# A change to a kernel

A Trainium2 kernel in raw Bass. Each change is traced through the code before it is run; then its result is given, and at the end why.

## The inputs

From the reference program:

~~~python
D_MODEL = 2048
BATCH = 1
SEQ = 512
DEPTH = 2
DEC_BATCH = 8
DEC_SEQ = 8
PAST_LEN = 2048
PAGE_SIZE = 128
A_HEADS = 16
A_KV_HEADS = 2
A_GROUP = A_HEADS // A_KV_HEADS
A_HEAD_DIM = 64
A_WIDTH = A_HEADS * A_HEAD_DIM
A_KV_WIDTH = A_KV_HEADS * A_HEAD_DIM
WINDOW = 128
CHUNK = 128
B_GROUPS = 4
B_WIDTH = D_MODEL - A_WIDTH
B_GROUP_DIM = B_WIDTH // B_GROUPS
EVEN_IN = 2 * A_WIDTH + 2 * A_KV_WIDTH + 3 * B_WIDTH
EVEN_OUT = A_WIDTH + B_WIDTH
R_HEADS = 8
R_KEY_DIM = D_MODEL // R_HEADS
R_VAL_DIM = 2 * R_KEY_DIM
R_K_WIDTH = R_HEADS * R_KEY_DIM
R_V_WIDTH = R_HEADS * R_VAL_DIM
R_CHUNK = 128
RET_IN = 2 * R_K_WIDTH + 2 * R_V_WIDTH
MEM_LEN = 256
X_HEADS = 4
X_HEAD_DIM = 128
X_WIDTH = X_HEADS * X_HEAD_DIM
N_ATTN_LAYERS = (DEPTH + 1) // 2
N_RET_LAYERS = DEPTH // 2
EPS = 1e-6
NEG_INF = -1e30
F32 = jnp.float32
kernel_name = 'hybrid_swa_gmlp_retention_step'
_drawn_inputs = setup_inputs
def setup_inputs(seed: int = 0) -> dict:
    key = jax.random.key(seed)
    ks = iter(jax.random.split(key, 32))
    def nrm(shape, scale):
        return scale * jax.random.normal(next(ks), shape, F32)
    na, nr = N_ATTN_LAYERS, N_RET_LAYERS
    return {
        'x_prompt': nrm((BATCH, SEQ, D_MODEL), 1.0),
        'x_sample': nrm((DEC_BATCH, DEC_SEQ, D_MODEL), 1.0),
        'cache_win_k': nrm((na, DEC_BATCH, WINDOW, A_KV_HEADS, A_HEAD_DIM), 1.0),
        'cache_win_v': nrm((na, DEC_BATCH, WINDOW, A_KV_HEADS, A_HEAD_DIM), 1.0),
        'state_ret': nrm((nr, DEC_BATCH, R_HEADS, R_KEY_DIM, R_VAL_DIM), 0.3),
        'cache_mem_k': nrm((DEPTH, DEC_BATCH, MEM_LEN, X_HEADS, X_HEAD_DIM), 1.0),
        'cache_mem_v': nrm((DEPTH, DEC_BATCH, MEM_LEN, X_HEADS, X_HEAD_DIM), 1.0),
        'mem_prompt': nrm((BATCH, MEM_LEN, D_MODEL), 1.0),
        'norm_mix': 1.0 + nrm((DEPTH, D_MODEL), 0.02),
        'w_in_even': nrm((na, D_MODEL, EVEN_IN), D_MODEL ** -0.5),
        'attn_sinks': nrm((na, A_HEADS), 1.0),
        'w_spatial': nrm((na, B_GROUPS, CHUNK, CHUNK), CHUNK ** -0.5),
        'b_spatial': 1.0 + nrm((na, B_GROUPS, CHUNK), 0.1),
        'norm_v_g': 1.0 + nrm((na, B_WIDTH), 0.02),
        'norm_v_b': nrm((na, B_WIDTH), 0.02),
        'w_out_even': nrm((na, EVEN_OUT, D_MODEL), EVEN_OUT ** -0.5),
        'w_in_ret': nrm((nr, D_MODEL, RET_IN), D_MODEL ** -0.5),
        'w_out_ret': nrm((nr, R_V_WIDTH, D_MODEL), R_V_WIDTH ** -0.5),
        'norm_cross': 1.0 + nrm((DEPTH, D_MODEL), 0.02),
        'norm_mem': 1.0 + nrm((DEPTH, D_MODEL), 0.02),
        'w_xq': nrm((DEPTH, D_MODEL, X_WIDTH), D_MODEL ** -0.5),
        'w_xk': nrm((DEPTH, D_MODEL, X_WIDTH), D_MODEL ** -0.5),
        'w_xv': nrm((DEPTH, D_MODEL, X_WIDTH), D_MODEL ** -0.5),
        'w_xo': nrm((DEPTH, X_WIDTH, D_MODEL), X_WIDTH ** -0.5),
        'norm_final': 1.0 + nrm((D_MODEL,), 0.02),
    }
def setup_inputs(seed=0):
    import zlib
    import numpy as np
    out = dict(_drawn_inputs(seed))
    spreads = {}
    factors = {'norm_v_g': 2.741,
     'norm_v_b': 2.874,
     'norm_cross': 8.0,
     'norm_mem': 2.803,
     'norm_final': 2.838}
    for name, (base, spread) in spreads.items():
        noise = np.random.default_rng([zlib.crc32(name.encode()), seed]).standard_normal(out[name].shape)
        drawn = base * np.exp(spread * noise) if base else spread * noise
        out[name] = __import__('jax').numpy.asarray(drawn.astype(out[name].dtype))
    for name, factor in factors.items():
        out[name] = (out[name] * factor).astype(out[name].dtype)
    return out
~~~

## The kernel

This version passes the check below. Parts that the changes do not touch are left out, as marked.

~~~python
from contextlib import ExitStack
import numpy as np
import concourse.bass as bass
from concourse import mybir
F32 = mybir.dt.float32
F32R = mybir.dt.float32r
ALU = mybir.AluOpType
ACT = mybir.ActivationFunctionType
AXX = mybir.AxisListType.X
P = 128
D = 2048
KT = D // P
SEQ = 512
DEC_B, DEC_T = 8, 8
NS = DEC_B * DEC_T
NT = SEQ // P
AH, AD, AG = 16, 64, 8
AW = AH * AD
WIN = 128
BW = D - AW
BG = 4
EVEN_IN = 2 * AW + 2 * 128 + 3 * BW
RH, RK, RV = 8, 256, 512
XH, XD, MEM = 4, 128, 256
XW = XH * XD
EPS = 1e-6
CW = 512
GK = 2
GPC = KT // GK
RING = 4
PT = NT + 1
# ... lines 32 to 82 left out
class Lin:
    def __init__(self, c, k=0, i=0):
        self.c, self.k, self.i = c, k, i
    def at(self, d=0):
        return self.c + d + (self.k * self.i if self.k else 0)
    def quarter(self, d=0):
        return (self.c + d) // RING + ((self.k // RING) * self.i if self.k else 0)
class BankPlan:
    def __init__(self):
        self.uses, self.fulls, self.where = [0] * 8, [0] * 8, {}
    def add(self, stage, names, trips=1):
# ... lines 94 to 104 left out
def acc_uses(tag, tiles):
    return [((tag, t), t, t != tiles[-1]) for t in tiles]
ALL = list(range(NT + 1))
E_POINTS = [(2, "qT"), (6, "Kb"), (10, "Ss"), (17, "pTs"), (25, "PVs")] + \
# ... lines 109 to 114 stand in the diff
    [(5 + 9 * c, f"U{c}0") for c in range(NT)] + [(7 + 9 * c, f"U{c}1") for c in range(NT)] + \
    [(p, f"W{b}0") for b, p in enumerate((3, 8, 12, 17, 21, 26, 30, 35))] + \
    [(p + 1, f"W{b}1") for b, p in enumerate((3, 8, 12, 17, 21, 26, 30, 35))]
RC_DRAINS = [(p + 3 if n[0] == "O" else p, n) for p, n in RC_POINTS]
RA_POINTS = [(4, "M00"), (8, "M01"), (12, "M02"), (18, "M10"), (22, "M11"), (26, "M12")]
RZ_POINTS = [(2 + 3 * n, name) for n, (_, name) in enumerate(RA_POINTS)]
# ... lines 121 to 124 left out
def make_plan():
    plan = BankPlan()
    plan.groups = {}
    plan.xt, plan.st = {}, {}
    state = Bag()
    state.g, state.xt, state.st, state.hi = 0, 0, 0, 0
    def weights(stage, chunks):
        plan.groups[stage] = state.g
        state.g += GPC * chunks
    def xt(stage, batches):
        plan.xt[stage] = state.xt
# ... lines 136 to 139 left out
    plan.hi = {}
    def highs(stage, n):
        plan.hi[stage] = state.hi
        state.hi += n
    def sqrt(stage, n):
        plan.st[stage] = state.st
        state.st += n
# ... lines 147 to 149 left out
    for c in range(4):
        plan.add("mem", acc_uses(c, [2 * (c // 2), 2 * (c // 2) + 1]))
    sqrt("n0", 1)
    xt("n0", 18)
    weights("even", 11)
    plan.add("kvq", [(n, b, s) for c in range(3) for n, b, s in acc_uses(c, ALL)])
# ... lines 156 to 163 stand in the diff
    weights("eout", 4)
    plan.add("eout", acc_uses("acc", ALL), trips=4)
    for layer in range(2):
        s = f"x{layer}"
        sqrt(s, 1)
# ... lines 169 to 198 left out
    plan.total = state.g
    return plan
PLAN = make_plan()
def build(nc, I, O, consts, rdec_d, zmask_d, x_scratch, mix_scratch):
    plan = PLAN
    with ExitStack() as ctx:
# ... lines 205 to 215 left out
        stat = sb("stat", [P, 96])
        bn = sb("bn", [P, 12])
# ... lines 218 to 222 left out
        def C(name, rows=P):
            o, w = COFF[name]
            return cst[0:rows, o:o + w]
# ... lines 226 to 239 left out
        X = R2[:, 0:5 * D].rearrange("p (t n) -> p t n", n=D)
        Z = R1[:, 0:5 * D].rearrange("p (t n) -> p t n", n=D)
        xg = Z
        c = Carve(R2, 5 * D)
        gbc, _, diag = c.take(D), c.take(512), c.take(NT + 1, P)
# ... lines 245 to 248 left out
        KV, SG = c.take(5, 256), c.take(5, AW)
        qst, qT, kT = c.take(NT, P), c.take(SEQ), c.take(SEQ + NS)
        S = c.take(2, 260)
        pT, qTs, oTs = c.take(4, P), c.take(DEC_B, 64), c.take(AG, NS)
        qs, kTs, Kraw, Vraw = c.take(64), c.take(WIN + NS), c.take(P), c.take(P)
        Ss, pTs = c.take(196), c.take(2 * P)
        wsT, wsTs = c.take(BG, P), c.take(BG, NS)
        bs, bss, sinkb, sinkr = c.take(BG), c.take(BG), c.take(AH), c.take(1)
# ... lines 257 to 263 stand in the diff
        Px, cpT, Ox, Sb = c.take(XH, MEM), c.take(8, P), c.take(XW), c.take(CW)
        c = Carve(R2, 5 * D)
        KVb = c.take(3, 2, XW)
        Vb = [qc[:, 0:2], qc[:, 2:4], Vm, KVb[:, 0], KVb[:, 1], KVb[:, 2],
# ... lines 268 to 284 left out
        squares_done, var_ready, std_ready = sem("squares_done"), sem("var_ready"), sem("std_ready")
        xn_ready, xt_hi_ready, stat_zero = sem("xn_ready"), sem("xt_hi_ready"), sem("stat_zero")
# ... lines 287 to 292 left out
        kb_in, vn_ready, small_in, ln_in = sem("kb_in"), sem("vn_ready"), sem("small_in"), sem("ln_in")
        ws_zeroed, ws_ready, sg_ready = sem("ws_zeroed"), sem("ws_ready"), sem("sg_ready")
# ... lines 295 to 298 left out
        v_in = [sem(f"values_in{b}") for b in range(DEC_B)]
# ... lines 300 to 305 left out
        def is_free(stage, name, i=0):
            b, n, _ = use(stage, name, i)
            return free[b], n + 1
        def is_full(stage, name, i=0):
            b, _, m = use(stage, name, i)
            return full[b], m + 1
        def is_drained(stage, name, i=0):
            b, n, _ = use(stage, name, i)
            return free[b], n + 2
        def was_full(stage, name, i=0):
# ... lines 316 to 328 left out
        def rows(t):
            return P if t < NT else NS
        block = ctx.enter_context(nc.Block())
        @block.sync
        def _(sp):
            def group(L, g, w, k0, col, width=CW):
                if not (L.k == 0 and L.c + g < RING):
                    sp.wait_ge(lo_ready, L.at(g - RING + 1))
                src = w.rearrange("(k p) n -> p k n", p=P)[:, k0:k0 + GK, bass.ds(col, width)]
                sp.dma_start(raw[:, g % RING, :, 0:width], src).then_inc(raw_loaded[g % RING], 16)
            def chunk(L, w, col, width=CW, k0=0):
                for g in range(GPC):
                    group(L, g, w, k0 + GK * g, col, width)
# ... lines 342 to 362 left out
            def chunk_a(L, h):
                for g in range(GPC):
                    sp.wait_ge(lo_ready, L.at(g - RING + 1))
                    for n, loaded in enumerate((raw_loaded, keys_loaded)):
                        src = wr.rearrange("(k p) n -> p k n", p=P)[:, GK * g:GK * g + GK, bass.ds(n * RH * RK + RK * h, RK)]
# ... lines 368 to 380 left out
            for t in ALL:
# ... lines 382 to 385 left out
                dst = O.y_prompt[0, t * P:(t + 1) * P, :] if t < NT else O.y_sample.rearrange("b t d -> (b t) d")
# ... lines 387 to 398 left out
        def _(pe):
# ... lines 400 to 430 left out
            def xt_tile(stage, t, at, src):
                per, m = (4, P) if t < NT else (8, NS)
                for q in range(KT // per):
                    pe.wait_ge(*is_free(stage, ("xt", at + q)))
                    bk = bank_of(stage, ("xt", at + q))
                    for k in range(per):
                        mm = tp(bk[:, k * m:(k + 1) * m], src[0:m, (q * per + k) * P:(q * per + k + 1) * P], m)
                    mm.then_inc(FULL(stage, ("xt", at + q)), 1)
# ... lines 439 to 447 left out
            def norm(stage, first_xn):
                for t in ALL:
                    pe.wait_ge(xn_ready, first_xn + t + 1)
                    norm_tile(stage, 4 * t, xg[:, t], diag[:, t], rows(t))
# ... lines 452 to 484 left out
            pe.wait_ge(ws_ready, 1)
# ... lines 486 to 490 left out
            def window_step(stage, j, i, name):
                pe.wait_ge(*is_free(stage, name, i))
                bk = bank_of(stage, name)
                kind = name.rstrip("0123")
# ... lines 495 to 507 left out
                elif kind == "QK":
                    ks = 0 if b else P
                    for kv in range(2):
                        if kv:
                            pe.drain()
# ... lines 513 to 538 left out
            def window_steps(stage, j, i, step):
                for point, name in E_POINTS:
                    if point == step:
                        window_step(stage, j, i, name)
            for pair in range(4):
                stage = f"pair{pair}"
# ... lines 545 to 551 stand in the diff
                            pe.wait_ge(*is_free("mixv", (t, q)))
                            bk = bank_of("mixv", (t, q))
                            for g in (2 * q, 2 * q + 1):
                                lhs = wsT[:, g] if t < NT else wsTs[0:NS, g]
                                mm = pe.matmul(bk[0:rows(t), (g % 2) * 256:(g % 2) * 256 + 256], lhs,
                                               Z[0:rows(t), t, AW + 256 * g:AW + 256 * g + 256], start=True, stop=True)
# ... lines 558 to 768 left out
            L = base + GPC + 3 * GPC * h
# ... lines 770 to 776 left out
            for half in range(2):
                L = plan.groups["rout"] + 4 * GPC * half
# ... lines 779 to 783 left out
        def _(act):
# ... lines 785 to 795 left out
            def chunk(L, groups=GPC, g0=0, between=None, evac=None):
                for g in range(groups):
                    if between:
                        between(range(PT * g, PT * (g + 1)))
                    if evac and g == groups - 1:
                        evac()
                    hi(L, g0 + g + RING)
            def copy(dst, src, **kw):
                return act.activation(dst, src, ACT.Copy, **kw)
            def xt_hi(stage, n, t, q):
                act.wait_ge(*is_full(stage, ("xt", n)))
                bk = bank_of(stage, ("xt", n))
                if t < NT:
                    dst = xh[:, 4 * q:4 * q + 4, t * P:(t + 1) * P]
                    src = bk[:, :].rearrange("p (k n) -> p k n", n=P)
                else:
                    dst = xs[:, 8 * q:8 * q + 8, 0:NS]
                    src = bk[:, :].rearrange("p (k n) -> p k n", n=NS)
# ... lines 814 to 820 left out
            def squares(src, tiles, junk):
                for t in tiles:
                    r = rows(t)
                    act.drain()
                    act.activation(junk[0:r, :], src[0:r, t], ACT.Square, accum_out=sq[0:r, t, 0:1]).then_inc(squares_done, 1)
            def chunk_squares(stage, tag, i, n):
                for t in ALL:
# ... lines 828 to 831 left out
                    act.drain()
            def sqrt(n, cols):
                act.wait_ge(var_ready, n + 1)
                act.activation(stat[:, 16:16 + cols], stat[:, 8:8 + cols], ACT.Sqrt).then_inc(std_ready, 1)
            def load_gain(g, xn_before):
                if xn_before:
                    act.wait_ge(xn_ready, xn_before)
                act.dma_start(gbc, g.partition_broadcast(P)).then_inc(g_in, 16)
            def load_x(scratch):
                for t in range(NT):
                    src = x_scratch[t * P:(t + 1) * P, :] if scratch else I.x_prompt[0, t * P:(t + 1) * P, :]
                    act.dma_start(X[:, t], src).then_inc(x_in, 16)
                src = x_scratch[SEQ:SEQ + NS, :] if scratch else I.x_sample.rearrange("b t d -> (b t) d")
                act.dma_start(X[0:NS, NT], src).then_inc(x_in, 16)
            act.dma_start(cst[:, :], consts).then_inc(consts_in, 16)
            for m in range(2):
                act.dma_start(memX[:, m], I.mem_prompt[0, m * P:(m + 1) * P, :]).then_inc(mem_in, 16)
# ... lines 849 to 867 left out
            def mem_evac(ch):
                l = ch // 2
                if ch >= 2:
                    act.wait_ge(mem_stored[ch % 2], 32)
                for m in range(2):
                    t = 2 * l + m
                    if m == 0:
                        act.wait_ge(*is_full("mem", (ch, t)))
                        bk = bank_of("mem", (ch, t))
                    else:
                        act.wait_ge(w_used, plan.groups["mem"] + GPC * (ch + 1))
                        bk = bank[t]
                    copy(memKV[:, ch % 2, m], bk[:, :]).then_inc(FREE("mem", (ch, t)), 1)
                act.drain()
                out = (O.mem_k_prompt, O.mem_v_prompt)[ch % 2]
                for m in range(2):
                    act.dma_start(out[l, 0, m * P:(m + 1) * P].rearrange("m h d -> m (h d)"), memKV[:, ch % 2, m]).then_inc(mem_stored[ch % 2], 16)
            for ch in range(4):
                chunk(Lin(plan.groups["mem"] + GPC * ch), evac=lambda: mem_evac(ch))
            sqrt(plan.st["n0"], 5)
# ... lines 888 to 905 stand in the diff
                    act.wait_ge(*is_full("kvq", (ch, t)))
                    bk = bank_of("kvq", (ch, t))
                    if ch == 0:
                        ins = copy(KV[:, t], bk[:, 0:256])
                    else:
# ... lines 911 to 917 stand in the diff
            act.wait_ge(*is_full("epre", "kTs"))
            bk = bank_of("epre", "kTs")
            copy(kTs[:, WIN:WIN + NS], bk[:, 0:NS]).then_inc(FREE("epre", "kTs"), 1)
            act.wait_ge(*is_full("epre", "qTs"))
            bk = bank_of("epre", "qTs")
            copy(qTs.rearrange("p b (g t) -> p g b t", t=DEC_T), bk[:, :].rearrange("p (g b t) -> p g b t", g=AG, t=DEC_T))\
# ... lines 924 to 928 left out
            act.drain()
            for out, cache, o in ((O.win_k_sample, I.cache_win_k, 0), (O.win_v_sample, I.cache_win_v, P)):
                act.dma_start(out[0, :, 0:WIN - DEC_T].rearrange("b w k d -> b (w k d)"),
                              cache[0, :, DEC_T:WIN].rearrange("b w k d -> b (w k d)")).then_inc(outs_done, 16)
                for b in range(DEC_B):
                    act.dma_start(out[0, b, WIN - DEC_T:WIN].rearrange("w k d -> w (k d)"), KV[b * DEC_T:(b + 1) * DEC_T, NT, o:o + P])\
# ... lines 935 to 942 stand in the diff
                if kind == "QK":
                    act.drain()
                    act.wait_ge(neg_ready, 4 * j + (b + 1))
                    ks = 0 if b else P
                    for kv in range(2):
                        ins = act.activation(S[:, kv, ks:257], S[:, kv, ks:257], ACT.Exp, bias=stat[:, 24 + kv:25 + kv],
                                             accum_out=stat[:, 26 + kv:27 + kv])
                    ins.then_inc(p_ready, 1)
# ... lines 951 to 954 left out
                elif kind != "PV":
                    act.wait_ge(*is_full(stage, name, i))
                    bk = bank_of(stage, name)
                    if kind == "qT":
                        ins = copy(qT, bk[:, :])
                    elif kind == "Kb":
                        ins = copy(kTs[:, 0:P], bk[:, 0:P])
                    elif kind == "pT":
                        src = bk[:, :].rearrange("p (a n) -> p a n", n=P)
                        ins = copy(pT, src) if b else copy(pT[:, 1:4:2], src[:, 1:4:2])
                    elif kind == "pTs":
                        copy(pTs[:, 0:P], bk[:, 0:P])
                        ins = copy(pTs[0:NS, P:2 * P], bk[0:NS, P:2 * P])
                    else:
# ... lines 969 to 974 stand in the diff
            def gate_evac(stage, tag, i, n, buf, sbuf):
                for t in range(NT):
                    act.wait_ge(*is_full(stage, (tag, t), i))
                    bk = bank_of(stage, (tag, t))
                    if t >= 2:
                        act.wait_ge(gated, 5 * n + (t - 1))
# ... lines 981 to 986 stand in the diff
                if pair == 2:
                    return
# ... lines 989 to 994 stand in the diff
                        ins = act.activation(SG[:, t, bass.ds(CW * i, CW)], bk[:, :], ACT.Silu)
                    ins.then_inc(FREE(stage, ("acc", t)), 1)
                if pair == 1:
                    act.wait_ge(*is_drained(stage, ("acc", NT), i))
                    g = SG[0:NS, NT, bass.ds(CW * i, CW)]
                    act.activation(g, g, ACT.Silu).then_inc(sg_ready, 1)
            for pair in range(4):
                stage = f"pair{pair}"
                with act.Fori(0, 2) as i:
                    j = 2 * pair + i
                    for dst, src in ((Kraw, I.cache_win_k), (Vraw, I.cache_win_v)):
                        act.dma_start(dst, src[0].rearrange("b w k d -> b w (k d)")[j]).then_inc(kb_in, 16)
                    chunk(Lin(base + GPC * (3 + 2 * pair), GPC, i),
# ... lines 1008 to 1014 stand in the diff
                        r = rows(t)
                        for q in range(2):
                            act.wait_ge(*is_full("mixv", (t, q)))
                        if t == NT:
                            act.wait_ge(vn_out, 16)
                        for g in range(BG):
                            bias = bs[:, g:g + 1] if t < NT else bss[0:r, g:g + 1]
                            ins = act.activation(Z[0:r, t, AW + 256 * g:AW + 256 * g + 256],
                                                 bank_of("mixv", (t, g // 2))[0:r, (g % 2) * 256:(g % 2) * 256 + 256], ACT.Identity, bias=bias)
                            if g % 2:
                                ins.then_inc(FREE("mixv", (t, g // 2)), 1)
# ... lines 1026 to 1032 left out
            def cross(l):
# ... lines 1034 to 1037 left out
                act.wait_ge(xn_ready, 9 + 10 * l + 1)
                act.dma_start(KVb[:, 0], O.mem_k_prompt[l, 0].rearrange("(m p) h d -> p m (h d)", p=P)).then_inc(cross_in, 16)
                def load_k(b):
                    s = (b + 1) % 3
                    act.dma_start(KVb[:, s], I.cache_mem_k[l, b].rearrange("(m p) h d -> p m (h d)", p=P)).then_inc(k_in[s], 16)
                def load_v(b):
                    act.dma_start(Vb[b], I.cache_mem_v[l, b].rearrange("(m p) h d -> p m (h d)", p=P)).then_inc(v_in[b], 16)
# ... lines 1045 to 1066 left out
                for t in range(NT):
# ... lines 1068 to 1070 left out
                    for h in range(XH):
                        bk = bank[2 * (t % 2) + h // 2]
                        ins = act.activation(Px[:, h], bk[:, (h % 2) * MEM:(h % 2 + 1) * MEM], ACT.Exp, scale=XD ** -0.5,
                                             bias=stat[:, 56 + 4 * (t % 2) + h:57 + 4 * (t % 2) + h],
                                             accum_out=stat[:, 48 + 4 * (t % 2) + h:49 + 4 * (t % 2) + h])
                        if h % 2:
                            ins.then_inc(FREE(st, f"S{t}{h // 2}"), 1)
# ... lines 1078 to 1100 left out
                for half in range(2):
                    ins = act.activation(Px[:, half], bk[:, half * MEM:(half + 1) * MEM], ACT.Exp, scale=XD ** -0.5,
# ... lines 1103 to 1136 left out
            def load_state(h, b):
                src = I.state_ret[0].rearrange("b h (k p) e -> b h p k e", p=P)[b, h]
# ... lines 1139 to 1170 left out
            def mixed_step(stage, h, i, name):
# ... lines 1172 to 1178 left out
                else:
                    dst, src = mt[:, :, SEQ:SEQ + NS], bk[:, 0:2 * NS].rearrange("p (k n) -> p k n", k=2)
# ... lines 1181 to 1184 left out
            def load_mix(half, g):
                k = slice(GK * g, GK * g + GK)
                src = mix_scratch[KT * half + GK * g:KT * half + GK * g + GK].rearrange("k p n -> p k n")
# ... lines 1188 to 1214 left out
            L = Lin(base + 2 * GPC + 3 * GPC * h)
# ... lines 1216 to 1249 left out
            for t in (1, 3):
                copy(xg[:, t], xg[:, t], scale=stat[:, 32 + t:33 + t]).then_inc(y_act, 1)
        @block.vector
        def _(v):
            def do(ins):
                v.drain()
                return ins
            def newton(dst, var, std, tmp):
                do(v.reciprocal(dst, std))
                do(v.tensor_tensor(tmp, dst, dst, ALU.mult))
                do(v.scalar_tensor_tensor(tmp, tmp, -0.5, var, ALU.mult, ALU.mult))
                do(v.tensor_scalar(tmp, tmp, 1.5, None, ALU.add))
                do(v.tensor_tensor(dst, dst, tmp, ALU.mult))
            def rms_scales(n, squares, cols):
                v.wait_ge(squares_done, squares)
                do(v.tensor_reduce(stat[:, 0:cols], sq[:, 0:cols], AXX, ALU.add))
                do(v.tensor_scalar(stat[:, 8:8 + cols], stat[:, 0:cols], 1.0 / D, EPS, ALU.mult, ALU.add).then_inc(var_ready, 1))
                v.wait_ge(std_ready, n + 1)
                newton(stat[:, 32:32 + cols], stat[:, 8:8 + cols], stat[:, 16:16 + cols], stat[:, 40:40 + cols])
            def scale_tile(t):
                return v.tensor_scalar(diag[:, t], ident, stat[:, 32 + t:33 + t], None, ALU.mult)
            def xt_lo(stage, n, t, q):
# ... lines 1272 to 1277 left out
                else:
                    k = slice(8 * q, 8 * q + 8)
                    do(v.tensor_tensor(xs[:, k, NS:2 * NS], bk[:, :].rearrange("p (k n) -> p k n", n=NS), xs[:, k, 0:NS].bitcast(F32),
                                       ALU.subtract).then_inc(FREE(stage, ("xt", n)), 1))
            def xt_tile(stage, n0, t):
                for q in range(4 if t < NT else 2):
                    xt_lo(stage, n0 + q, t, q)
            def norm(stage):
                for t in ALL:
                    scale_tile(t).then_inc(xn_ready, 1)
                v.drain()
                for t in ALL:
                    xt_tile(stage, 4 * t, t)
            def sample_sum(dst, bk, ins_sem, width=CW):
                do(v.tensor_copy(dst, bk[0:NS, 0:width]))
                do(v.tensor_tensor(dst, bk[NS:2 * NS, 0:width], dst, ALU.add).then_inc(ins_sem, 1))
            v.memset(sq[:, :, :], 0.0)
            v.memset(stat[:, 0:88], 1.0).then_inc(stat_zero, 1)
            for b in range(8):
                v.memset(bn[:, b:b + 1], 0.0).then_inc(free[b], 1)
            v.drain()
# ... lines 1299 to 1302 left out
            for l in range(2):
                if l == 1:
                    v.wait_ge(g_in, 32)
                for m in range(2):
                    if l == 1:
                        v.wait_ge(*is_full("mem", ("xt", 4 * m + 3)))
                    do(v.tensor_tensor(memG[:, m], memX[:, m], gbc, ALU.mult).then_inc(xn_ready, 1))
                for m in range(2):
                    for q in range(4):
# ... lines 1312 to 1331 stand in the diff
                f = FREE("kvq", (ch, NT))
                if ch == 0:
                    sample_sum(KV[0:NS, NT], bank[NT], f, 256)
                else:
                    z = Z[0:NS, NT, 0:AW].rearrange("p (g k d) -> p k g d", g=AG, k=2)[:, ch - 1]
# ... lines 1337 to 1342 stand in the diff
            v.wait_ge(*is_drained("epre", "kT"))
            slope, dist = C("slope"), C("dist")
            def e_stage(stage, j, i):
                v.wait_ge(*was_full(stage, "qT", i))
                src = Z[:, 0:NT, 0:AW].rearrange("p t (k n) -> p t k n", k=2)[:, :, :, bass.ds(AD * j, AD)]
                v.tensor_copy(qst.rearrange("p t (k d) -> p t k d", k=2), src)
                do(v.tensor_copy(qs, qTs[:, j]).then_inc(q_staged, 1))
            def window_step(stage, j, i, name):
                kind = name.rstrip("0123")
                b = int(name[-1]) if kind in ("QK", "RD", "PV") else 0
                if kind == "QK":
# ... lines 1354 to 1357 left out
                    for kv in range(2):
                        ins = v.scalar_tensor_tensor(S[:, kv, ks:256], dist[:, ks:256], slope[:, bass.ds(AG * kv + j, 1)],
                                                     bk[:, kv * 256 + ks:kv * 256 + 256], ALU.mult, ALU.add)
                    ins.then_inc(FREE(stage, name), 1)
# ... lines 1362 to 1367 stand in the diff
                elif kind == "PV":
                    v.wait_ge(*is_full(stage, name, i))
                    bk = bank_of(stage, name)
                    dst = Z[:, b, 0:AW].rearrange("p (k n) -> p k n", k=2)[:, :, bass.ds(AD * j, AD)]
                    do(v.tensor_tensor(dst, bk[:, 0:P].rearrange("p (k d) -> p k d", k=2),
                                       rden[:, b % 2].unsqueeze(2).to_broadcast([P, 2, AD]), ALU.mult).then_inc(FREE(stage, name), 1))
                elif kind == "Ss":
# ... lines 1375 to 1378 left out
                    v.tensor_tensor(Ss[:, WIN:WIN + NS], bk[:, WIN:WIN + NS], cst[:, bass.ds(o - DEC_T * j, NS)], ALU.add)\
                        .then_inc(FREE(stage, name), 1)
                    do(v.tensor_copy(Ss[:, 192:193], sinkr))
                    do(v.tensor_reduce(stat[:, 37:38], Ss[:, 0:193], AXX, ALU.max))
                    do(v.tensor_scalar(stat[:, 28:29], stat[:, 37:38], -1.0, None, ALU.mult).then_inc(sneg_ready, 1))
                elif kind == "Sr":
# ... lines 1385 to 1390 stand in the diff
                    d = dst(t)
                    do(v.tensor_tensor(d, d, buf[:, t % 2], ALU.mult).then_inc(gated, 1))
                v.wait_ge(w_used, L.at(GPC))
                sample_sum(sbuf[0:NS, :], bank[NT], FREE(stage, (tag, NT)))
                v.wait_ge(sil_ready, n + 1)
                d = dst(NT)
                do(v.tensor_tensor(d, d, sbuf[0:NS, :], ALU.mult).then_inc(gated, 1))
            for pair in range(4):
                stage = f"pair{pair}"
                if pair == 2:
                    for q in range(2):
                        v.wait_ge(*is_drained("mixv", (NT, q)))
                with v.Fori(0, 2) as i:
                    j = 2 * pair + i
# ... lines 1405 to 1410 stand in the diff
                    cols = bass.ds(AW + CW * i, CW)
                    if pair == 0:
                        v.wait_ge(w_used, L.at(GPC))
                        sample_sum(Z[0:NS, NT, cols], bank[NT], FREE(stage, ("acc", NT)))
                    elif pair == 1:
                        v.wait_ge(w_used, L.at(GPC))
                        sample_sum(SG[0:NS, NT, bass.ds(CW * i, CW)], bank[NT], FREE(stage, ("acc", NT)))
                    elif pair == 2:
                        for t in range(NT):
                            v.wait_ge(*is_full(stage, ("acc", t), i))
                            bk = bank_of(stage, ("acc", t))
                            do(v.tensor_tensor(Z[:, t, cols], bk[:, :], Z[:, t, cols], ALU.mult).then_inc(FREE(stage, ("acc", t)), 1))
                        v.wait_ge(w_used, L.at(GPC))
                        sample_sum(sils[0:NS, :], bank[NT], FREE(stage, ("acc", NT)))
                        do(v.tensor_tensor(Z[0:NS, NT, cols], Z[0:NS, NT, cols], sils[0:NS, :], ALU.mult))
                    else:
                        gate_mul(stage, "acc", i, i, L, lambda t: Z[0:rows(t), t, cols], sil, sils)
                if pair == 0:
# ... lines 1429 to 1450 stand in the diff
            zs = Z[0:NS, NT, 0:AW].rearrange("p (k g d) -> p g k d", k=2, d=AD)
            gs = SG[0:NS, NT].rearrange("p (k g d) -> p g k d", k=2, d=AD)
            for n in range(2):
                v.wait_ge(*is_full("epost", f"o{n}"))
# ... lines 1455 to 1461 left out
            def residual(stage, tag, i, L, cols, groups, gained=False):
                for t in ALL:
# ... lines 1464 to 1470 left out
                    do(v.tensor_tensor(x, bank[t][0:r, :], x, ALU.add).then_inc(FREE(stage, (tag, t)), 1))
# ... lines 1472 to 1480 left out
            def cross(l):
# ... lines 1482 to 1487 left out
                def neg(t):
# ... lines 1489 to 1492 left out
                    do(v.tensor_scalar(stat[:, 56 + 4 * (t % 2):60 + 4 * (t % 2)], stat[:, 64:68], -scale, None, ALU.mult).then_inc(cneg, 1))
                neg(0)
                for t in range(NT):
# ... lines 1496 to 1505 left out
                    do(v.tensor_tensor(Ox.rearrange("p (h n) -> p h n", n=P), bk[:, :].rearrange("p (h n) -> p h n", n=P),
                                       stat[:, 80:84].unsqueeze(2).to_broadcast([P, XH, P]), ALU.mult).then_inc(FREE(st, f"PV{t}"), 1))
# ... lines 1508 to 1542 left out
            def values_step(stage, h, i, name):
# ... lines 1544 to 1552 left out
                elif name == "T4":
                    v.wait_ge(*is_drained(stage, name, i))
                    for k in range(2):
                        ins = v.tensor_tensor(qz[:, k], qkT[:, k, SEQ:SEQ + NS].unsqueeze(1).to_broadcast([P, DEC_B, NS]), zm, ALU.mult)
# ... lines 1557 to 1665 left out
def kernel(**inputs):
# ... lines 1667 to 1670 left out
    arrays, I, O = {}, Bag(), Bag()
# ... lines 1672 to 1674 left out
        I.w_in_ret, I.w_out_ret, I.norm_cross, I.norm_mem, I.w_xq, I.w_xk, I.w_xv, I.w_xo, I.norm_final = [
            nc.dram_tensor(f"in_{n}", given[n].shape, F32, kind="ExternalInput").ap() for n in _INS]
# ... lines 1677 to 1682 left out
        aps.append(nc.dram_tensor(name, a.shape, F32, kind="ExternalInput").ap())
# ... lines 1684 to 1686 left out
    x_scratch = nc.dram_tensor("x_scratch", (SEQ + NS, D), F32).ap()
    mix_scratch = nc.dram_tensor("mix_scratch", (2 * KT, P, SEQ + NS), F32).ap()
# ... lines 1689 to 1691 left out
~~~

## The check

Each version is built for the chip and then run in the instruction-level simulator with its race detector on. The run must end, and the outputs must be finite and agree with the reference within bounds. A version can fail by a data race, a semaphore race, a deadlock, NaN or inf, wrong values, a read of memory that it has not written, or a refusal by the build. The simulator fills memory that was never written with NaN and refuses most reads of bytes that still belong to an earlier tile. The race detector takes semaphore waits and drains, with what follows from them, as order. Queue order serves between TensorE's matmuls and transposes, except in the row-tile case below; on another engine it does not order a compute instruction's write after an earlier compute instruction's read, whatever the distance. It also counts as data races, when nothing orders them, two engines on one PSUM bank and 32-partition quadrant, reads included; two matmuls from different row tiles of one tiling mode into one bank and quadrant; and two Pool instructions in which different Q7 cores both read or both write the same 16 partitions, the cores being counted from each operand's start partition. A wait on an engine's compute instruction covers its earlier compute instructions. Most reads of SBUF or PSUM bytes last written under another tensor's name are refused, padding included.

## Change 1, to the kernel above

~~~diff
--- before.py
+++ after.py
@@ -109,6 +109,7 @@
     [(7 + 8 * b, f"QK{b}") for b in range(NT)] + [(11 + 8 * b, f"pT{b}") for b in range(NT)] + \
     [(13 + 8 * b, f"PV{b}") for b in range(NT)]
 E_POINTS.sort()
+LN_POINTS = [16, 32]
 E_BANK = dict(qT=5, Kb=7, Ss=7, pTs=7, PVs=7, QK=5, pT=6, PV=7)
 RB_POINTS = [(2 + 4 * c, f"T{c}") for c in range(NT)] + [(5 + 4 * c, f"ST{c}") for c in range(NT)] + [(18, "T4"), (22, "ST4")]
 RC_POINTS = [(2, "OI")] + [(4 + 9 * c, f"O{c}") for c in range(NT)] + \
@@ -156,8 +157,8 @@
     plan.add("epre", [("kT", 5, True), ("kTs", 6, True), ("qTs", 7, True), ("wsT", 5, True)])
     for pair in range(4):
         plan.add(f"pair{pair}", [(n, E_BANK[n.rstrip("0123")], True) for _, n in E_POINTS] + acc_uses("acc", ALL), trips=2)
-        if pair == 0:
-            sqrt("ln", 1)
+        if pair == 1:
+            sqrt("ln", 5)
             plan.add("mixv", [((t, q), 5 + q, True) for t in ALL for q in range(2)])
     plan.add("epost", [("o0", 5, True), ("o1", 6, True)])
     xt("zt", 18)
@@ -257,7 +258,7 @@
         rden = c.take(2, 2)
         sil, sils = c.take(2, CW), c.take(CW)
         gate_area = SG.rearrange("p t n -> p (t n)")
-        lng, lnb = gate_area[:, 0:BW], gate_area[:, BW:2 * BW]
+        lng, lnb = SG[:, 0:2, CW:], SG[:, 2:4, CW:]
         wraw = gate_area[:, 0:BG * P].rearrange("p (g n) -> p g n", n=P)
         c = Carve(R1)
         qc, cqT, ckT, Vm = c.take(5, XW), c.take(XH, SEQ + NS), c.take(XH, MEM), c.take(2, XW)
@@ -545,7 +546,7 @@
                 with pe.Fori(0, 2) as i:
                     gemm(Lin(base + GPC * (3 + 2 * pair), GPC, i), stage, "acc", i,
                          between=lambda step: window_steps(stage, 2 * pair + i, i, step))
-                if pair == 0:
+                if pair == 1:
                     for t in ALL:
                         pe.wait_ge(vn_ready, t + 1)
                         for q in range(2):
@@ -888,18 +889,27 @@
             xt_all("n0", ALL)
             act.wait_ge(xn_ready, 9)
             act.wait_ge(ws_zeroed, 1)
-            for dst, src in ((wraw, I.w_spatial[0].rearrange("g i j -> i g j")), (sinkb, I.attn_sinks[0].partition_broadcast(P)),
-                             (bs, I.b_spatial[0].rearrange("g i -> i g"))):
-                act.dma_start(dst, src, allow_slow_non_contiguous=True).then_inc(small_in, 16)
-            for b in range(DEC_B):
-                r = slice(b * DEC_T, (b + 1) * DEC_T)
-                for g in range(BG):
-                    act.dma_start(wsTs[r, g, r], I.w_spatial[0, g, 0:DEC_T, 0:DEC_T].rearrange("t j -> j t"),
+            def small_loads(n):
+                if n == 0:
+                    for dst, src in ((wraw, I.w_spatial[0].rearrange("g i j -> i g j")), (sinkb, I.attn_sinks[0].partition_broadcast(P)),
+                                     (bs, I.b_spatial[0].rearrange("g i -> i g"))):
+                        act.dma_start(dst, src, allow_slow_non_contiguous=True).then_inc(small_in, 16)
+                elif n < 16 and n % 2 == 0:
+                    for hd in (n, n + 1):
+                        act.dma_start(sinkr[hd * DEC_T:(hd + 1) * DEC_T, :], I.attn_sinks[0, hd:hd + 1].partition_broadcast(DEC_T))\
+                            .then_inc(small_in, 16)
+                elif n >= GPC * 2:
+                    b = n - GPC * 2
+                    r = slice(b * DEC_T, (b + 1) * DEC_T)
+                    for g in range(BG):
+                        act.dma_start(wsTs[r, g, r], I.w_spatial[0, g, 0:DEC_T, 0:DEC_T].rearrange("t j -> j t"),
+                                      allow_slow_non_contiguous=True).then_inc(small_in, 16)
+                    act.dma_start(bss[r, :], I.b_spatial[0, :, 0:DEC_T].rearrange("g t -> t g"),
                                   allow_slow_non_contiguous=True).then_inc(small_in, 16)
-                act.dma_start(bss[r, :], I.b_spatial[0, :, 0:DEC_T].rearrange("g t -> t g"),
-                              allow_slow_non_contiguous=True).then_inc(small_in, 16)
-            for hd in range(AH):
-                act.dma_start(sinkr[hd * DEC_T:(hd + 1) * DEC_T, :], I.attn_sinks[0, hd:hd + 1].partition_broadcast(DEC_T)).then_inc(small_in, 16)
+                if n == 1:
+                    for hd in range(2):
+                        act.dma_start(sinkr[hd * DEC_T:(hd + 1) * DEC_T, :], I.attn_sinks[0, hd:hd + 1].partition_broadcast(DEC_T))\
+                            .then_inc(small_in, 16)
             base = plan.groups["even"]
             def kvq_evac(ch):
                 for t in range(NT):
@@ -911,7 +921,7 @@
                         ins = copy(Z[:, t, (ch - 1) * CW:ch * CW], bk[:, :], scale=AD ** -0.5)
                     ins.then_inc(FREE("kvq", (ch, t)), 1)
             for ch in range(3):
-                chunk(Lin(base + GPC * ch), evac=lambda: kvq_evac(ch))
+                chunk(Lin(base + GPC * ch), between=lambda steps: small_loads(GPC * ch + steps[0] // PT), evac=lambda: kvq_evac(ch))
             act.wait_ge(*is_full("epre", "kT"))
             bk = bank_of("epre", "kT")
             copy(kT[:, 0:SEQ], bk[:, :]).then_inc(FREE("epre", "kT"), 1)
@@ -935,8 +945,8 @@
                         .then_inc(outs_done, 16)
             for out, o in ((O.win_k_prompt, 0), (O.win_v_prompt, P)):
                 act.dma_start(out[0, 0].rearrange("w k d -> w (k d)"), KV[:, NT - 1, o:o + P]).then_inc(outs_done, 16)
-            act.dma_start(lng, I.norm_v_g[0].partition_broadcast(P)).then_inc(ln_in, 16)
-            act.dma_start(lnb, I.norm_v_b[0].partition_broadcast(P)).then_inc(ln_in, 16)
+            act.dma_start(lng, I.norm_v_g[0].partition_broadcast(P).rearrange("p (a n) -> p a n", a=2)).then_inc(ln_in, 16)
+            act.dma_start(lnb, I.norm_v_b[0].partition_broadcast(P).rearrange("p (a n) -> p a n", a=2)).then_inc(ln_in, 16)
             def window_step(stage, j, i, name):
                 kind = name.rstrip("0123")
                 b = int(name[-1]) if kind in ("QK", "pT", "PV") else 0
@@ -969,6 +979,10 @@
                         ins = copy(oTs.rearrange("p g (b t) -> p g b t", t=DEC_T)[:, :, j], bk[:, 0:NS].rearrange("p (g t) -> p g t", t=DEC_T))
                     ins.then_inc(FREE(stage, name), 1)
             def window_steps(stage, j, i, steps):
+                if stage == "pair1":
+                    for n, point in enumerate(LN_POINTS):
+                        if point in steps:
+                            norm_sqrt(2 * i + (n + 1))
                 for point, name in E_POINTS:
                     if point in steps:
                         window_step(stage, j, i, name)
@@ -981,6 +995,9 @@
                     act.activation(buf[:, t % 2], bk[:, :], ACT.Silu).then_inc(FREE(stage, (tag, t)), 1)
                 act.wait_ge(*is_drained(stage, (tag, NT), i))
                 act.activation(sbuf[0:NS, :], sbuf[0:NS, :], ACT.Silu).then_inc(sil_ready, 1)
+            def norm_sqrt(n):
+                act.wait_ge(var_ready, plan.st["ln"] + n + 1)
+                act.activation(stat[:, 36:37], stat[:, 35:36], ACT.Sqrt).then_inc(std_ready, 1)
             def pair_evac(stage, pair, i):
                 if pair == 3:
                     return gate_evac(stage, "acc", i, i, sil, sils)
@@ -989,6 +1006,8 @@
                 for t in range(NT):
                     act.wait_ge(*is_full(stage, ("acc", t), i))
                     bk = bank_of(stage, ("acc", t))
+                    if pair == 1 and t == 0:
+                        act.wait_ge(vn_ready, 2 * i + 3)
                     if pair == 0:
                         ins = copy(Z[:, t, bass.ds(AW + CW * i, CW)], bk[:, :])
                     else:
@@ -1008,7 +1027,8 @@
                           between=lambda steps: window_steps(stage, j, i, steps),
                           evac=lambda: pair_evac(stage, pair, i))
                 if pair == 0:
-                    sqrt(plan.st["ln"], 5)
+                    norm_sqrt(0)
+                if pair == 1:
                     act.wait_ge(vn_ready, 5)
                     act.dma_start(O.chunk_v[0].rearrange("b t n -> (b t) n"), Z[0:NS, NT, AW:D]).then_inc(vn_out, 16)
                     for t in ALL:
@@ -1312,20 +1332,20 @@
                         xt_lo("mem", 8 * l + 4 * m + q, 2 * l + m, q)
             rms_scales(plan.st["n0"], 7, 5)
             v.wait_ge(g_in, 48)
+            for t in range(NT):
+                do(v.tensor_tensor(xg[:, t], X[:, t], gbc, ALU.mult))
+            for t in range(NT):
+                scale_tile(t).then_inc(xn_ready, 1)
+            v.drain()
             for t in ALL:
-                r = rows(t)
-                if t == NT:
+                if t == 2:
                     for n in range(2):
                         v.wait_ge(mem_stored[n], 64)
-                do(v.tensor_tensor(xg[0:r, t], X[0:r, t], gbc[0:r], ALU.mult))
-            norm("n0")
+                    v.tensor_tensor(xg[0:NS, NT], X[0:NS, NT], gbc[0:NS], ALU.mult)
+                    do(scale_tile(NT))
+                    do(v.tensor_copy(stat[0:NS, 88:89], stat[0:NS, 0:1]).then_inc(xn_ready, 1))
+                xt_tile("n0", 4 * t, t)
             do(v.memset(wsTs, 0.0).then_inc(ws_zeroed, 1))
-            v.wait_ge(small_in, 16 * (3 + DEC_B * (BG + 1) + AH))
-            for g in range(BG):
-                do(v.tensor_tensor(wsTs[0:NS, g], wsTs[0:NS, g], C("smask", NS), ALU.mult))
-            for g in range(BG):
-                ins = v.tensor_tensor(wraw[:, g], wraw[:, g], C("tril"), ALU.mult)
-            do(ins.then_inc(ws_ready, 1))
             base = plan.groups["even"]
             for ch in range(3):
                 v.wait_ge(w_used, Lin(base + GPC * ch).at(GPC))
@@ -1337,6 +1357,12 @@
                     do(v.tensor_copy(z, bank[NT][0:NS, :].rearrange("p (g d) -> p g d", d=AD)))
                     do(v.tensor_tensor(z, bank[NT][NS:2 * NS, :].rearrange("p (g d) -> p g d", d=AD), z, ALU.add))
                     do(v.tensor_scalar(z, z, AD ** -0.5, None, ALU.mult).then_inc(f, 1))
+            v.wait_ge(small_in, 16 * (3 + DEC_B * (BG + 1) + AH))
+            for g in range(BG):
+                ins = v.tensor_tensor(wraw[:, g], wraw[:, g], C("tril"), ALU.mult)
+            do(ins.then_inc(ws_ready, 1))
+            for g in range(BG):
+                do(v.tensor_tensor(wsTs[0:NS, g], wsTs[0:NS, g], C("smask", NS), ALU.mult))
             for t in range(NT):
                 v.wait_ge(*is_drained("kvq", (2, t)))
             v.wait_ge(*is_drained("epre", "qTs"))
@@ -1362,6 +1388,9 @@
                     do(v.tensor_copy(S[:, :, 256:257], sinkb.rearrange("p (k g) -> p k g", k=2)[:, :, bass.ds(j, 1)]))
                     do(v.tensor_reduce(stat[:, 30:32], S[:, :, ks:257], AXX, ALU.max))
                     do(v.tensor_scalar(stat[:, 24:26], stat[:, 30:32], -1.0, None, ALU.mult).then_inc(neg_ready, 1))
+                elif kind == "LN":
+                    n = int(name[-1])
+                    layer_norm(2 * i + (n + 1), 2 * i + n, P)
                 elif kind == "RD":
                     v.wait_ge(p_ready, 4 * j + (b + 1))
                     do(v.reciprocal(rden[:, b % 2], stat[:, 26:28]))
@@ -1385,6 +1414,19 @@
                     v.wait_ge(sexp_done, j + 1)
                     do(v.reciprocal(stat[:, 38:39], stat[:, 29:30]))
                     do(v.tensor_scalar(Ss[:, 0:192], Ss[:, 0:192], stat[:, 38:39], None, ALU.mult).then_inc(sp_ready, 1))
+            def layer_norm(n, t, r):
+                z = Z[0:r, bass.ds(t, 1), AW:D].rearrange("p a (b n) -> p (a b) n", b=2) if not isinstance(t, int) else \
+                    Z[0:r, t, AW:D].rearrange("p (b n) -> p b n", b=2)
+                for q in range(2):
+                    v.bn_stats(bn[0:r, 6 * q:6 * q + 6], z[:, q])
+                v.drain()
+                do(v.bn_aggr(stat[0:r, 70:72], bn[0:r, :]))
+                do(v.tensor_scalar(stat[0:r, 35:36], stat[0:r, 71:72], EPS, None, ALU.add).then_inc(var_ready, 1))
+                v.wait_ge(std_ready, plan.st["ln"] + 1 + n)
+                newton(stat[0:r, 34:35], stat[0:r, 35:36], stat[0:r, 36:37], stat[0:r, 32:33])
+                do(v.tensor_scalar(z, z, stat[0:r, 70:71], stat[0:r, 34:35], ALU.subtract, ALU.mult))
+                do(v.tensor_tensor(z, z, lng[0:r], ALU.mult))
+                do(v.tensor_tensor(z, z, lnb[0:r], ALU.add).then_inc(vn_ready, 1))
             def gate_mul(stage, tag, i, n, L, dst, buf, sbuf):
                 for t in range(NT):
                     v.wait_ge(*is_drained(stage, (tag, t), i))
@@ -1405,6 +1447,8 @@
                     e_stage(stage, j, i)
                     tasks = sorted([(p, n) for p, n in E_POINTS if n not in ("qT", "Kb")] + [(14, "Sr")] +
                                    [(12 + 8 * b, f"RD{b}") for b in range(NT)])
+                    if pair == 1:
+                        tasks = sorted(tasks + [(p - 1, f"LN{n}") for n, p in enumerate(LN_POINTS)])
                     for _, n in tasks:
                         window_step(stage, j, i, n)
                     L = Lin(base + GPC * (3 + 2 * pair), GPC, i)
@@ -1429,22 +1473,7 @@
                     for t in range(NT):
                         v.wait_ge(*is_drained(stage, ("acc", t), 1))
                     v.wait_ge(ln_in, 32)
-                    for t in ALL:
-                        r = rows(t)
-                        for q in range(2):
-                            v.bn_stats(bn[0:r, 6 * q:6 * q + 6], Z[0:r, t, AW + CW * q:AW + CW * (q + 1)])
-                        v.drain()
-                        do(v.bn_aggr(stat[0:r, 70 + 2 * t:72 + 2 * t], bn[0:r, :]))
-                    var = stat[:, 70:80].rearrange("p (t a) -> p t a", a=2)[:, :, 1]
-                    do(v.tensor_scalar(stat[:, 8:13], var, EPS, None, ALU.add).then_inc(var_ready, 1))
-                    v.wait_ge(std_ready, plan.st["ln"] + 1)
-                    newton(stat[:, 32:37], stat[:, 8:13], stat[:, 16:21], stat[:, 40:45])
-                    for t in ALL:
-                        r = rows(t)
-                        z = Z[0:r, t, AW:D]
-                        do(v.tensor_scalar(z, z, stat[0:r, 70 + 2 * t:71 + 2 * t], stat[0:r, 32 + t:33 + t], ALU.subtract, ALU.mult))
-                        do(v.tensor_tensor(z, z, lng[0:r, :], ALU.mult))
-                        do(v.tensor_tensor(z, z, lnb[0:r, :], ALU.add).then_inc(vn_ready, 1))
+                    layer_norm(0, NT, NS)
             v.wait_ge(sg_ready, 2)
             for t in range(NT):
                 do(v.tensor_tensor(Z[:, t, 0:AW], Z[:, t, 0:AW], SG[:, t], ALU.mult).then_inc(z_ready, 1))
~~~

### Trace

1. The hunks, in order.
- `LN_POINTS = [16, 32]` is new.
- The plan moves `sqrt("ln", …)` and `mixv` (banks 5, 6) from after pair 0 to after pair 1, with 5 square roots for 1.
- `lng`, `lnb` become `SG[:, 0:2, CW:]` and `SG[:, 2:4, CW:]`, both [P, 2, 512].
- PE issues mixv after pair 1.
- ACT's small loads are spread over the kvq chunks (`small_in`), and the `lng`/`lnb` DMAs get a 2-part shape.
- ACT gains `norm_sqrt` (stat columns 35, 36; `var_ready`, `std_ready`) and a `vn_ready` wait in pair 1's evacuation; `chunk_v` and mixv evacuation move to pair 1.
- DVE reorders the n0 norm (`xn_ready`, stat column 88), moves the masks after kvq (`ws_ready`), and gains `layer_norm` (stat 32, 34–36, 70–71, `bn`, Z, `vn_ready`).

2. The plan. The order of square roots is n0, ln, x0. Moving "ln" from pair 0 to pair 1 passes no other `sqrt`, so its base holds and x0 moves up by 4. DVE increments `var_ready` once per `layer_norm`: one after pair 0, two in each trip of pair 1, five in all. ACT calls `norm_sqrt(0)`, then 1, 2 at i=0 and 3, 4 at i=1, also five. For n=3, ACT waits st+4 and DVE waits `plan.st["ln"] + 1 + n` = st+4. The counts agree. All three engines place mixv after pair 1, as the plan does.

3. Small loads. GPC = 8 and PT = 5, so `steps[0] // PT` is g and n runs 0..23. At n=0 there are 3 DMAs. At n=1 there are 2 sinkr rows (heads 0, 1). At n=2, 4, …, 14 there are 2 each, heads 2..15. At n=16..23 there are 5 each for b=0..7. The total is 3+16+40 = 59. The wait is `16 * (3 + DEC_B * (BG + 1) + AH)`, which is 16·59. Every row is loaded once.

4. Does the later wait for `small_in` close a cycle? DVE reaches it after three waits on `w_used`, and ACT issues the loads inside those same chunks without waiting for DVE's masks. `pe.wait_ge(ws_ready, 1)` stands after left-out lines. The plan puts `wsT` after `kT` on bank 5, and kT is built from KV, an output of kvq. A wait just ahead of the wsT transposes therefore comes after kvq. The exact neighbours are not printed, but nothing printed gives a cycle.

`ws_ready` now rises before wsTs is masked. The printed reader of wsTs is mixv, which waits for `vn_ready`, incremented by DVE much later and after drains. That is ordered.

5. The n0 norm. DVE makes xg 0..3, drains, and four scale tiles raise `xn_ready` from 4 to 8. At t=2 it waits for `mem_stored`: 2 layers × 2 DMAs × 16 = 64, all issued by ACT before n0. Then come xg[NT] and `do(scale_tile(NT))`. That drain covers both, and the `tensor_copy` raises `xn_ready` to 9.

Does someone need 9 sooner? PE's tile 4 comes after tiles 0..3. DVE's tiles 0 and 1 need only ACT's `xt_hi` of those tiles, which precede ACT's wait for 9. No cycle. stat has 96 columns, so column 88 is in bounds, and its source, column 0, was written by the reduction.

6. Bytes under lng and lnb. `wraw` is the first 512 columns of SG tile 0; `lng` is columns 512..1023 of tiles 0 and 1, and `lnb` those of tiles 2 and 3. They are disjoint. Tiles 2 and 3 are new ground for this load, but its DMA comes after ACT has waited for `xn_ready` 9, all n0 transposes and the epre banks, so the norm's readers of X, which holds these bytes, are finished.

Pair 1 writes SG through `bass.ds(CW * i, CW)`. At i=0 this is columns 0..511, which leaves lng and lnb alone. At i=1 it is 512..1023, which destroys them. Is the last reader finished? `act.wait_ge(vn_ready, 2 * i + 3)` is 5 at i=1. `vn_ready` is 1 after NT, 3 after trip 0, and 5 only after tile 3's final add with lnb. The wait at t=0 covers the later tiles. DVE's sample sum touches SG tile 4 only.

7. Deadlock in pair 1. ACT's group 3 covers steps 15..19. It runs `norm_sqrt` before QK1 at 15. DVE's sorted tasks put (15, "LN0") ahead of (15, "QK1"). Before LN0, DVE does RD0 (12), PV0 (13) and Sr (14). These need ACT's QK0, Ss and pT0, at points 7, 10 and 11, in groups 1 and 2, which come earlier. PE's PV0 is at step 13, group 2, whose `hi` ACT issued RING = 4 groups ahead.

Point 32 falls in ACT's group 6 (30..34), and `norm_sqrt` runs before QK3 at 31. DVE has (31, "LN1") before (31, "QK3"), and before it PV2 (29), fed by ACT's pT2 (27) in group 5. Evacuation comes at group 7, after both square roots. No cycle at i=0 or i=1. After pair 0, ACT's `norm_sqrt(0)` meets DVE's `layer_norm(0, NT, NS)`; DVE's waits ahead of it are on banks already evacuated and on `ln_in`, whose loads ACT issued earlier.

8. Statistics columns. The printed window code uses 24–31 and 37–38; `layer_norm` uses 32, 34, 35, 36, 70 and 71. ACT reads 35 after `var_ready`, which carries DVE's write, and writes 36. DVE reads 36 after `std_ready`. The next write of 35 comes after that wait, and ACT's next write of 36 waits for a later `var_ready`, past DVE's reciprocal. For NT only 64 rows of column 35 are new; the other rows hold n0's scales from `newton`, positive and written.

`bn_aggr`, `newton` and the scalar reads each follow a drain, as the Trainium skill's VectorE page asks for a statistic used as the next scalar.

9. Z and mixv. DVE waits for every `("acc", t)` of pair 0, trip 1, to be drained before its first norm, so tiles 0..3 are complete for pair 1. PE waits `vn_ready` t+1, but now the first increment belongs to NT. Does PE at t=0, with value 1, read tile 0 too soon? PE comes here after trip 1 of pair 1, whose PV3 rests on ACT's pT3, in turn on the exponentials, which wait for DVE's `neg_ready` of QK3. DVE issued that after LN1, with drains. So all four tiles are ordered before mixv, and t=4 waits for 5 anyway.

ACT's `chunk_v` waits for 5, and its write of tile NT waits for `vn_out`. DVE's multiply in pair 2 still waits for mixv to be drained.

10. Operands. `Z[0:r, bass.ds(t, 1), AW:D]` is [P, 1, 1024]. The rearrangement joins a size-1 axis to b=2, giving [P, 2, 512] at steps 512 and 1; the outer step of 2048 belongs to an axis of one element and need not survive. How the builder treats the join is not printed. `z[:, q]` has 512 elements per partition, as before. lng has shape [P, 2, 512] with step 1024, which matches. All inputs start at partition 0. Tile index 2i+n is 0, 1 and then 2, 3.

11. No fault is found. The riskiest new access is pair 1's trip-1 write of SG over lng and lnb, closed by `act.wait_ge(vn_ready, 2 * i + 3)`. What remains is the joined axis in `layer_norm` and the unseen neighbours of the `ws_ready` wait. The forecast is that the version passes.

Verdict before the run: it passes the check (chance of passing: 84 in 100).

### Result

The version passed the check.

## Why change 1 passed

A near version deadlocked:

~~~text
DeadlockException: Deadlock detected!
simulate(): machine quiescent with 27 timeline(s) still parked — deadlock:
  core 0 I-10474: parked on SemWait { wait: SyncWait { sync_type: semaphore, id: 147, ant_name: Some("neg_ready"), wait_mode: sem_ge_reg, wait_value: None, wait_reg: Some("Activation_tmp_10471") }, receive_overhead_ns: 8 }
  core 0 I-1133: parked on SemWait { wait: SyncWait { sync_type: semaphore, id: 108, ant_name: Some("hi_ready"), wait_mode: sem_ge_reg, wait_value: None, wait_reg: Some("Pool_tmp_1130") }, receive_overhead_ns: 35 }
[cut]
~~~

From that version to this one:

~~~diff
--- before.py
+++ after.py
@@ -980,11 +980,11 @@
                     ins.then_inc(FREE(stage, name), 1)
             def window_steps(stage, j, i, steps):
-                for point, name in E_POINTS:
-                    if point in steps:
-                        window_step(stage, j, i, name)
                 if stage == "pair1":
                     for n, point in enumerate(LN_POINTS):
                         if point in steps:
                             norm_sqrt(2 * i + (n + 1))
+                for point, name in E_POINTS:
+                    if point in steps:
+                        window_step(stage, j, i, name)
             def gate_evac(stage, tag, i, n, buf, sbuf):
                 for t in range(NT):
~~~

The easiest place to break is the handshake between ACT and DVE inside pair 1. DVE's sorted tasks hold (15, "LN0") just before (15, "QK1"). `layer_norm` raises `var_ready`, then stops at `v.wait_ge(std_ready, plan.st["ln"] + 1 + n)`, which only ACT's `norm_sqrt` satisfies. QK1's `neg_ready` comes after that on DVE.

On ACT, point 16 falls in steps 15..19, the group that also holds QK1 at 15. The line that keeps this right is `norm_sqrt(2 * i + (n + 1))`, placed ahead of the `E_POINTS` loop. ACT serves the square root before it waits on `neg_ready`. Point 32 has the same shape with QK3 at 31, in steps 30..34.

The near version ran the `E_POINTS` loop first. ACT then waited at `act.wait_ge(neg_ready, 4 * j + (b + 1))` while DVE waited for a square root queued behind that wait. The message shows an Activation wait parked on `neg_ready`. The Pool wait on `hi_ready` is likely its consequence, since ACT also issues `hi`. The visible text names neither DVE's `std_ready` wait nor the trip, so the first trip's QK1 is the likely place.

The rule comes from the code: each engine meets its waits in issue order.

The trace in hindsight. The forecast was right, and step 7 decided it: it compared ACT's order inside groups 3 and 6 with DVE's sorted order, and the near version's deadlock is what that order prevents. Step 8 misstates its source: for a stale statistic read as the next scalar, the Trainium skill's VectorE page names a semaphore, an intervening Vector op or strict ordering as the cure. Recounted: 59 small loads (3 + 16 + 40), five `var_ready` increments, `vn_ready` at 1, 3 and 5. Step 4 rested on left-out lines around `pe.wait_ge(ws_ready, 1)`, and step 10 left open how the builder joins the size-1 axis. The pass settles both for the build and the simulator; a run on the chip is not shown.

To carry over. When work that needs an answer from another engine is interleaved into two engines' step lists, check within each shared step group that both engines place the request and the answer on the same side of their other mutual waits.
